# A change to a kernel

A Trainium2 kernel in Tile for eight cores. Each change is traced through the code before it is run; then its result is given, and at the end why.

## The inputs

From the reference program:

~~~python
D_MODEL = 2048
BATCH = 1
SEQ = 256
DEPTH = 1
CHUNK = 64
N_MEM = 256
MIX_WIDTH = D_MODEL
CONV_CH = MIX_WIDTH // 2
CONV_WIDTH = 31
SGU_CH = MIX_WIDTH - CONV_CH
SGU_GROUPS = 8
SGU_GROUP_DIM = SGU_CH // SGU_GROUPS
GMLP_CHUNK = 128
XA_HEADS = 4
XA_HEAD_DIM = D_MODEL // XA_HEADS
D_FF = 5632
MACARON_SCALE = 0.5
RMS_EPS = 1e-6
LN_EPS = 1e-5
kernel_name = "hybrid_conformer_conv_gmlp_macaron"
_drawn_inputs = setup_float32
def setup_float32(seed: int = 0) -> dict:
    key = jax.random.key(0)
    ks = jax.random.split(key, 32)
    L, D, F = DEPTH, D_MODEL, D_FF
    def nrm(k, shape, fan_in):
        return jax.random.normal(k, shape, jnp.float32) * (fan_in ** -0.5)
    def gain(k, shape):
        return 1.0 + 0.05 * jax.random.normal(k, shape, jnp.float32)
    def bias(k, shape, s=0.02):
        return s * jax.random.normal(k, shape, jnp.float32)
    return {
        "x": jax.random.normal(ks[0], (BATCH, SEQ, D), jnp.float32),
        "mem": jax.random.normal(ks[1], (BATCH, N_MEM, D), jnp.float32),
        "ffn1_norm": gain(ks[2], (L, D)),
        "ffn1_w_in": nrm(ks[3], (L, D, 2 * F), D),
        "ffn1_w_out": nrm(ks[4], (L, F, D), F),
        "mix_norm": gain(ks[5], (L, D)),
        "w_mix_in": nrm(ks[6], (L, D, 2 * CONV_CH + 2 * SGU_CH), D),
        "conv_w": nrm(ks[7], (L, CONV_WIDTH, CONV_CH), CONV_WIDTH),
        "conv_b": bias(ks[8], (L, CONV_CH)),
        "conv_ln_g": gain(ks[9], (L, CONV_CH)),
        "conv_ln_b": bias(ks[10], (L, CONV_CH)),
        "sgu_ln_g": gain(ks[11], (L, SGU_CH)),
        "sgu_ln_b": bias(ks[12], (L, SGU_CH)),
        "sgu_w": nrm(ks[13], (L, SGU_GROUPS, GMLP_CHUNK, GMLP_CHUNK), GMLP_CHUNK),
        "sgu_b": 1.0 + 0.1 * jax.random.normal(ks[14], (L, SGU_GROUPS, GMLP_CHUNK), jnp.float32),
        "out_norm_conv": gain(ks[15], (L, CONV_CH)),
        "out_norm_sgu": gain(ks[16], (L, SGU_CH)),
        "w_mix_out": nrm(ks[17], (L, MIX_WIDTH, D), MIX_WIDTH),
        "xattn_norm": gain(ks[18], (L, D)),
        "mem_norm": gain(ks[19], (L, D)),
        "w_q": nrm(ks[20], (L, D, D), D),
        "w_kv": nrm(ks[21], (L, D, 2 * D), D),
        "w_o": nrm(ks[22], (L, D, D), D),
        "ffn2_norm": gain(ks[23], (L, D)),
        "ffn2_w_in": nrm(ks[24], (L, D, 2 * F), D),
        "ffn2_w_out": nrm(ks[25], (L, F, D), F),
        "final_norm": gain(ks[26], (D,)),
    }
def setup_float32(seed=0):
    import zlib
    import numpy as np
    out = dict(_drawn_inputs(seed))
    spreads = {}
    factors = {'conv_b': 2.772,
     'conv_ln_b': 5.714,
     'sgu_ln_g': 3.541,
     'sgu_ln_b': 8.0,
     'xattn_norm': 8.0,
     'mem_norm': 8.0,
     'ffn2_norm': 3.941}
    for name, (base, spread) in spreads.items():
        noise = np.random.default_rng([zlib.crc32(name.encode()), seed]).standard_normal(out[name].shape)
        drawn = base * np.exp(spread * noise) if base else spread * noise
        out[name] = __import__('jax').numpy.asarray(drawn.astype(out[name].dtype))
    for name, factor in factors.items():
        out[name] = (out[name] * factor).astype(out[name].dtype)
    return out
def setup_inputs():
    return {k: jnp.asarray(v).astype(jnp.bfloat16) for k, v in setup_float32(0).items()}
~~~

## The kernel

This version passes the check below. Parts that the changes do not touch are left out, as marked.

~~~python
from contextlib import ExitStack, contextmanager
import concourse.bass as bass
import concourse.tile as tile
from concourse import mybir
from concourse.masks import make_identity
BF = mybir.dt.bfloat16
H = mybir.dt.float16
F32 = mybir.dt.float32
I32 = mybir.dt.int32
ALU = mybir.AluOpType
ACTF = mybir.ActivationFunctionType
AX = mybir.AxisListType
GROUPS = [list(range(8))]
ALL8 = ("core_a", "core_b", "hbm")
D = 2048
KT = 16
# ... lines 17 to 19 left out
def input_shard_spec():
    v = (None, ALL8)
    return {
# ... lines 23 to 35 left out
        "sgu_b": (None, ALL8, None),
        "out_norm_conv": v,
        "out_norm_sgu": v,
        "w_mix_out": (None, None, ALL8),
        "w_q": (None, None, ("core_a", "core_b")),
# ... lines 41 to 48 stand in the diff
        lat, pe, tmin = next(g)
        live.append([max(lat, tmin), prio, pe, g])
    t = 0.0
    while live:
        now = [x for x in live if x[0] <= t + 0.05]
# ... lines 54 to 64 stand in the diff
    nc = tc.nc
    V, A, G, T, S = nc.vector, nc.scalar, nc.gpsimd, nc.tensor, nc.sync
    ET = mybir.EngineType
    pid_s = S.partition_id()
    pid_v = V.partition_id()
    with ExitStack() as es:
        es.enter_context(nc.allow_non_contiguous_dma(reason="small vectors"))
        const = es.enter_context(tc.tile_pool(name="const", bufs=1))
        wpool = es.enter_context(tc.tile_pool(name="wpool", bufs=1))
        act = es.enter_context(tc.tile_pool(name="act", bufs=1))
        work = es.enter_context(tc.tile_pool(name="work", bufs=2))
# ... lines 76 to 92 stand in the diff
        S.dma_start(out=vec1[:], in_=ins["ffn1_norm"][0, :].rearrange("(k p) -> k p", p=128))
        xn_t = act.tile([128, 2, D], BF, name="xn", tag="natA")
        xn = [xn_t[:, 0, :], xn_t[:, 1, :]]
        load(xn[0], ins["x"][0, 0:128, :])
        idf = const.tile([128, 128], F32, name="idf")
        make_identity(nc, idf[:])
        idb = const.tile([128, 128], BF, name="idb")
        V.tensor_copy(out=idb[:], in_=idf[:])
        idh = const.tile([128, 128], H, name="idh")
        V.tensor_copy(out=idh[:], in_=idf[:])
        onesf = const.tile([128, 128], F32, name="onesf")
        V.memset(onesf[:], 1.0)
        onesb = const.tile([128, 128], BF, name="onesb")
# ... lines 106 to 108 left out
        vecs = const.tile([64, 128], BF, name="vecs")
        V.memset(vecs[:], 0.0)
        apad = const.tile([128, 30 + 256], H, name="apad")
        V.memset(apad[:, 0:30], 0.0)
        sel = const.tile([128, 64], F32, name="sel")
        V.tensor_copy(out=sel[:], in_=idf[:, bass.ds((pid_v % 2) * 64, 64)])
# ... lines 115 to 118 left out
        def ffn_loads(pre, w_in, w_out):
            wv = w_in[0].rearrange("(k p) f -> p k f", p=128)
            win, wout, todo = [], [], []
            def one_in(gu, c0, cn, off, kc):
                if len(win) <= kc:
                    win.append(wpool.tile([128, 8, 1408], BF, name=f"{pre}win{kc}", tag=f"win{kc}"))
                load(
                    win[kc][:, :, off : off + cn],
                    wv[:, kc * 8 : kc * 8 + 8, bass.ds(pid_s * FPC + (gu * 5632 + c0), cn)],
                )
            def one_out(k):
                kp = 128 if k < 5 else 64
                t = wpool.tile([128, D], BF, name=f"{pre}wout{k}", tag=f"wout{k}")
                if k == 5:
                    G.memset(t[64:128, :], 0.0)
                load(t[:kp, :], w_out[0, F0[k] : F0[k] + kp, :])
                wout.append(t)
            for (gu, c0, cn), off in zip(SEG, OFF):
                for kc in range(2):
                    todo.append(lambda gu=gu, c0=c0, cn=cn, off=off, kc=kc: one_in(gu, c0, cn, off, kc))
            for k in range(6):
                todo.append(lambda k=k: one_out(k))
            return win, wout, todo
        win1, wout1, todo = ffn_loads("f1", ins["ffn1_w_in"], ins["ffn1_w_out"])
        todo[0]()
        todo[1]()
        load(xn[1], ins["x"][0, 128:256, :])
# ... lines 146 to 148 left out
        for h in range(2):
            t = const.tile([128, 256], BF, name=f"xso{h}")
            S.dma_start(out=t[:], in_=ins["x"][0, h * 128 : (h + 1) * 128, bass.ds(pid_s * 256, 256)])
            xs_own.append(t)
        wmi = wpool.tile([128, KT, 4, 128], BF, name="wmi")
        wmiv = ins["w_mix_in"][0].rearrange("(k p) f -> p k f", p=128)
# ... lines 155 to 190 stand in the diff
            return vT[:, row[nm] + i : row[nm] + i + 1]
        def rpow(out, ss, scale, eps, n=1):
# ... lines 193 to 216 stand in the diff
            for nm, (shape, tag) in bufs.items():
                ex[nm] = act.tile(shape, H, name=nm, tag=tag)
            with tc.collective(
                replica_groups=GROUPS, shared_outs=[ex[n][:] for n in bufs], sems=len(bufs), stream=stream
            ) as c:
# ... lines 222 to 235 stand in the diff
        def off_g(f):
            return f * 128 if f < 2 else 640 + (f - 2) * 128
        def off_u(f):
            return 256 + f * 128 if f < 2 else 1024 + (f - 2) * 128
        def new_hid():
            hid = work.tile([128, 6, 128], H, name="hid")
            V.memset(hid[64:128, 5, :], 0.0)
            return hid
        def hid_evac(hid, f, gp, up, Rb):
            n = 128 if f < 5 else 64
            g = work.tile([128, 128], F32, name="ff_g", tag="w512", bufs=8)
            V.tensor_tensor(g[:n, :], gp, Rb[:n, :], ALU.mult)
            u = work.tile([128, 128], F32, name="ff_u", tag="w512", bufs=8)
            V.tensor_tensor(u[:n, :], up, Rb[:n, :], ALU.mult)
            th = work.tile([128, 128], F32, name="ff_th", tag="w512", bufs=8)
            A.activation(th[:n, :], g[:n, :], ACTF.Tanh, scale=0.5)
            V.tensor_tensor(u[:n, :], g[:n, :], u[:n, :], ALU.mult)
            V.scalar_tensor_tensor(hid[:n, f, :], th[:n, :], 1.0, u[:n, :], ALU.add, ALU.mult)
        def ffn_tile(win, xk, Rb, hid, f):
            ps = psA.tile([128, 2, 128], F32, name="ffps", tag="a")
            if f < 5:
                in_mm(win, xk, ps[:, 0, :], off_g(f))
                in_mm(win, xk, ps[:, 1, :], off_u(f))
                hid_evac(hid, f, ps[:, 0, :], ps[:, 1, :], Rb)
            else:
                in_mm(win, xk, ps[:, 0, :], 512)
                hid_evac(hid, f, ps[64:128, 0, :], ps[0:64, 0, :], Rb)
        def out_T(wout, hid, send, q):
            ps = psA.tile([128, 4, 128], F32, name="fops", tag="a")
            for c in range(4):
# ... lines 266 to 277 stand in the diff
            V.tensor_tensor(t1[:], r[:, 0:4, :], r[:, 4:8, :], ALU.add)
            t2 = work.tile([128, 2, 256], H, name="s8b", tag="w1k", bufs=5)
            V.tensor_tensor(t2[:], t1[:, 0:2, :], t1[:, 2:4, :], ALU.add)
            t3 = work.tile([128, 256], F32, name="s8c", tag="w1k", bufs=5)
            V.tensor_tensor(t3[:], t2[:, 0, :], t2[:, 1, :], ALU.add)
            return t3
        def x_pay(x, gname):
            pay = work.tile([128, 258], H, name="xpay", tag="pay", bufs=3)
            sq = work.tile([128, 2, 128], BF, name="xsq", tag="w512", bufs=8)
            A.activation(sq[:], x[:], ACTF.Square)
            for c in range(2):
                V.tensor_scalar(pay[:, c * 128 : c * 128 + 128], x[:, c, :], gcol(gname, c), None, ALU.mult)
            return pay, sq
        def x_send(pay, sq, nm):
# ... lines 292 to 299 stand in the diff
            V.tensor_reduce(out=st[:], in_=v, axis=AX.X, op=ALU.add)
            return st
        def bcast_rows(cols, n):
            dg = work.tile([128, 2, 128], F32, name="bdg", tag="w1k", bufs=5)
            for i in range(n):
                V.tensor_scalar(dg[:, i, :], idf[:], cols[:, i : i + 1], None, ALU.mult)
            ps = psB.tile([128, 2, 128], F32, name="bps", tag="s")
            T.matmul(ps[:, 0:n, :], onesf[:], dg[:, 0:n, :], start=True, stop=True)
            return ps
        def recv_x(nm):
            st = recv_stat(nm, 256, 1)
            r = work.tile([128, 1], F32, name="rx")
            rpow(r[:], st[:], 1.0 / D, RMS_EPS)
            e = ex[nm]
# ... lines 314 to 316 left out
        def rb_of(r):
            ps = bcast_rows(r, 1)
            Rb = work.tile([128, 128], F32, name="Rb")
            A.copy(Rb[:], ps[:, 0, :])
            return Rb
        x1, x2, x3, x3n, Rx, hid1, xres = {}, {}, {}, {}, {}, {}, {}
        xT = act.tile([128, KT, 256], H, name="xT", tag="xT")
        g1T = const.tile([128, 16], F32, name="g1T")
        gch = const.tile([128, 1], F32, name="gch")
        diag = const.tile([128, 31, 128], BF, name="diag")
# ... lines 327 to 333 stand in the diff
            r0 = 0
            for nm, src, n in [
                ("mem", ins["mem_norm"][0, :], 16),
                ("mix", ins["mix_norm"][0, :], 2),
                ("xattn", ins["xattn_norm"][0, :], 2),
                ("ffn2", ins["ffn2_norm"][0, :], 2),
                ("gconv", ins["out_norm_conv"][0, :], 1),
                ("gsgu", ins["out_norm_sgu"][0, :], 1),
            ]:
                G.dma_start(out=vecs[r0 : r0 + n, :], in_=src.rearrange("(k p) -> k p", p=128))
                row[nm] = r0
                r0 += n
            G.dma_start(out=vecs[r0 : r0 + 31, :], in_=ins["conv_w"][0, :, :])
            row["convw"] = r0
            def bload(nm, src, n):
                t = const.tile([128, n], BF, name=nm)
                G.dma_start(out=t[:], in_=src.partition_broadcast(128))
                w[nm] = t
            w["sw"] = const.tile([128, 128], BF, name="sw")
            G.dma_start(out=w["sw"][:], in_=ins["sgu_w"][0, 0, :, :])
            for nm, src in [("cb", ins["conv_b"][:, :]), ("sb", ins["sgu_b"][0, :, :])]:
                w[nm] = const.tile([128, 128], BF, name=nm)
                G.memset(w[nm][:], 0.0)
                G.dma_start(out=w[nm][0:1, :], in_=src)
            bload("clg", ins["conv_ln_g"][0, :], 128)
            bload("clb", ins["conv_ln_b"][0, :], 128)
            bload("slg", ins["sgu_ln_g"][0, :], 128)
            bload("slb", ins["sgu_ln_b"][0, :], 128)
            bload("gfin", ins["final_norm"][:], 256)
        def late_consts():
            pv = psB.tile([128, 64], BF, name="pv", tag="s")
# ... lines 365 to 371 left out
        def residuals():
            for h in range(2):
                pt = psB.tile([128, 2, 128], BF, name="xrp", tag="s")
# ... lines 375 to 382 left out
        def ffn1():
            yield (0, 0.3, 0)
            pv1 = psB.tile([128, 16], BF, name="pv1", tag="s")
            T.transpose(pv1[:], vec1[:], idb[0:16, 0:16])
            V.tensor_copy(out=g1T[:], in_=pv1[:])
            rr = work.tile([128, 2], F32, name="xrr")
            for h in range(2):
                hid1[h] = new_hid()
            ps = {}
            def gates(h, fs):
                for f in fs:
                    ps[h, f] = psA.tile([128, 2, 128], F32, name="ffps", tag="a")
                    in_mm(win1, xk1(h), ps[h, f][:, 0, :], off_g(f))
            def ups(h, fs):
                for f in fs:
                    in_mm(win1, xk1(h), ps[h, f][:, 1, :], off_u(f))
                    hid_evac(hid1[h], f, ps[h, f][:, 0, :], ps[h, f][:, 1, :], Rx[h])
            transpose_g(xn[0], g1T, xT, 0)
            row_ss(xn[0], rr[:, 0:1])
            gates(0, (0, 1))
            transpose_g(xn[1], g1T, xT, 1)
            row_ss(xn[1], rr[:, 1:2])
            small_loads()
            gates(1, (0, 1))
            for h in range(2):
                Rx[h] = rb_of(rr[:, h : h + 1])
            ups(0, (0, 1))
            ups(1, (0, 1))
            gates(0, (2, 3, 4))
            for h in range(2):
                ffn_tile(win1, xk1(h), Rx[h], hid1[h], 5)
            late_consts()
            ups(0, (2, 3, 4))
            diags(0, 31)
            for h, f in ((1, 2), (1, 3), (1, 4)):
# ... lines 418 to 428 stand in the diff
        def chain(h, ready):
            yield (0, 0, ready)
            t3 = sum8(f"rs1_{h}")
            x = act.tile([128, 2, 128], F32, name=f"x1_{h}", tag=f"x{h}", bufs=2)
            V.scalar_tensor_tensor(x[:].rearrange("p c t -> p (c t)"), t3[:], 0.25, xres[h][:].rearrange("p c t -> p (c t)"), ALU.mult, ALU.add)
            x1[h] = x
            pay, sq = x_pay(x, "mix")
            yield (2.2, 0.1, 0)
            x_send(pay, sq, f"e2_{h}")
            yield (HOP + 0.8, 2.1, 0)
            xk, r = recv_x(f"e2_{h}")
            pg = psA.tile([128, 2, 128], F32, name="mig", tag="a")
            for b in (1, 0):
                for k in range(KT):
                    T.matmul(pg[:, b, :], wmi[:, k, b, :], xk(k), start=(k == 0), stop=(k == KT - 1))
            Rb = rb_of(r)
            t = work.tile([128, 2, 128], F32, name="mi_t", tag="w1k", bufs=5)
            V.tensor_tensor(t[:], pg[:], Rb[:].unsqueeze(1).to_broadcast([128, 2, 128]), ALU.mult)
            th = work.tile([128, 128], F32, name="mi_th", tag="w512", bufs=8)
            A.activation(th[:], t[:, 1, :], ACTF.Tanh, scale=0.5)
            V.scalar_tensor_tensor(apad[:, 30 + h * 128 : 30 + h * 128 + 128], th[:], 1.0, t[:, 0, :], ALU.add, ALU.mult)
            yield (0, 2.1, 0)
            pu = psA.tile([128, 2, 128], F32, name="miu", tag="a")
            for k in range(KT):
                T.matmul(pu[:, 0, :], xk(k), wmi[:, k, 3, :], start=(k == 0), stop=(k == KT - 1))
            for k in range(KT):
                T.matmul(pu[:, 1, :], wmi[:, k, 2, :], xk(k), start=(k == 0), stop=(k == KT - 1))
            st = work.tile([128, 4], F32, name="mi_st")
            vs = work.tile([128, 128], F32, name="mi_vs")
            A.activation(vs[:], pu[:, 0, :], ACTF.Gelu, scale=r[:], accum_out=st[:, 2:3])
            jk = work.tile([128, 128], F32, name="mi_jk", tag="w512", bufs=8)
            A.activation(jk[:], vs[:], ACTF.Square, accum_out=st[:, 3:4])
            us = work.tile([128, 128], F32, name="mi_us")
            V.tensor_tensor(us[:], pu[:, 1, :], Rb[:], ALU.mult)
            A.activation(us[:], us[:], ACTF.Gelu)
            yield (0.1, 2.1, 0)
            pc = psB.tile([128, 128], F32, name="cps", tag="s")
            T.matmul(pc[:], onesb[:], w["cb"][:], start=True, stop=False)
            for k in range(31):
                T.matmul(pc[:], apad[:, h * 128 + k : h * 128 + k + 128], diag[:, k, :], start=False, stop=(k == 30))
# ... lines 469 to 476 stand in the diff
            V.tensor_scalar(mv[:].rearrange("p a b -> p (a b)"), s4[:], 1.0 / 1024, None, ALU.mult)
            mu = mv[:, :, 0]
            var = work.tile([128, 2], F32, name="mm_var")
            V.tensor_tensor(var[:], mu, mu, ALU.mult)
            V.tensor_tensor(var[:], mv[:, :, 1], var[:], ALU.subtract)
            rs = work.tile([128, 2], F32, name="mm_rs")
            rpow(rs[:], var[:], 1.0, LN_EPS, 2)
            pay = work.tile([128, 260], H, name="ypay", tag="pay", bufs=3)
            vn = work.tile([128, 128], F32, name="mm_vn", tag="w512", bufs=8)
            V.tensor_scalar(vn[:], vs[:], mv[:, 1, 0:1], rs[:, 1:2], ALU.subtract, ALU.mult)
            V.tensor_tensor(vn[:], vn[:], w["slg"][:], ALU.mult)
            vb = work.tile([128, 128], H, name="mm_vb", tag="w512", bufs=8)
            V.tensor_tensor(vb[:], vn[:], w["slb"][:], ALU.add)
            yield (1.9, 0.2, 0)
            pm = psB.tile([128, 128], F32, name="mmps", tag="s")
            T.matmul(pm[:], onesb[:], w["sb"][:], start=True, stop=False)
            T.matmul(pm[:], vb[:], swT[:], start=False, stop=True)
            yb = work.tile([128, 128], F32, name="mm_yb", tag="w512", bufs=8)
            V.tensor_tensor(yb[:], pm[:], us[:], ALU.mult)
            sq = work.tile([128, 128], BF, name="mm_sq", tag="w512", bufs=8)
            A.activation(sq[:], yb[:], ACTF.Square)
            V.tensor_scalar(pay[:, 128:256], yb[:], gcol("gsgu", 0), None, ALU.mult)
            sst = work.tile([128, 2], F32, name="mm_ss")
            z = work.tile([128, 128], F32, name="mm_z", tag="w512", bufs=8)
            V.tensor_scalar(z[:], cs[:], mv[:, 0, 0:1], rs[:, 0:1], ALU.subtract, ALU.mult)
            V.tensor_tensor(z[:], z[:], w["clg"][:], ALU.mult)
            V.tensor_tensor(z[:], z[:], w["clb"][:], ALU.add)
            th = work.tile([128, 128], F32, name="mm_th", tag="w512", bufs=8)
            A.activation(th[:], z[:], ACTF.Tanh, scale=0.5)
            y2 = work.tile([128, 128], H, name="mm_y2", tag="w512", bufs=8)
            V.scalar_tensor_tensor(y2[:], th[:], 1.0, z[:], ALU.add, ALU.mult)
            jk = work.tile([128, 128], F32, name="mi_jk", tag="w512", bufs=8)
            A.activation(jk[:], y2[:], ACTF.Square, scale=0.5, accum_out=sst[:, 0:1])
            yield (1.6, 0.2, 0)
            pss = psB.tile([128, 1], F32, name="ssps", tag="s")
            T.matmul(pss[:], sq[:], onesb[:, 0:1], start=True, stop=True)
            pt = psB.tile([128, 128], H, name="mmpt", tag="s")
# ... lines 514 to 521 stand in the diff
            r = work.tile([128, 2], F32, name="mo_r")
            rpow(r[:], st[:], 1.0 / 1024, RMS_EPS, 2)
            ps = psA.tile([128, 2, 2, 128], F32, name="mops", tag="a")
# ... lines 525 to 531 stand in the diff
            t = work.tile([128, 2, 2, 128], F32, name="mo_t", tag="w2k")
            for c in range(2):
                V.tensor_tensor(t[:, c, :, :], ps[:, c, :, :], Rb[:], ALU.mult)
            x = act.tile([128, 2, 128], F32, name=f"x2_{h}", tag=f"x{h}", bufs=2)
            V.tensor_tensor(x[:], t[:, :, 0, :], t[:, :, 1, :], ALU.add)
            V.tensor_tensor(x[:], x[:], x1[h][:], ALU.add)
            x2[h] = x
            pay, sq = x_pay(x, "xattn")
            yield (2.6, 0.1, 0)
            x_send(pay, sq, f"e5_{h}")
            yield (HOP + 0.5, 2.2, 0)
            nm = f"e5_{h}"
            e = ex[nm]
            xq = work.tile([128, KT, 64], H, name="xq", tag="w2k")
            src = e[:, :, 0:256].rearrange("p r (j t) -> p r j t", j=2)
            for j in range(2):
                V.tensor_copy(out=xq[:].rearrange("p (r j) t -> p r j t", j=2)[:, :, j, :], in_=src[:, :, j, bass.ds((pid_v % 2) * 64, 64)])
            st = recv_stat(nm, 256, 1)
            psq = psA.tile([128, 4, 64], F32, name="atq", tag="a")
# ... lines 551 to 557 stand in the diff
            V.tensor_copy(out=qT[:], in_=psq[:])
            r = work.tile([64, 1], F32, name="at_r")
            rpow(r[:], ps1[:], 512.0 / D, 512.0 * RMS_EPS)
            yield (0.5, 0.4, 0)
            if "kown" not in w:
                w["kown"] = True
                h2 = (pid_v // 2) * 2
                V.tensor_copy(out=kown[:].rearrange("p (a b) m -> p a (b m)", a=2), in_=ex["ek"][:, bass.ds(h2, 2), :])
            pss = psB.tile([64, 256], F32, name="atps", tag="s")
            for dt in range(4):
                T.matmul(pss[:], qT[:, dt, :], kown[:, dt, :], start=(dt == 0), stop=(dt == 3))
# ... lines 569 to 571 left out
            V.tensor_scalar(nb[:], mx[:], r[:], -1.0, ALU.mult, ALU.mult)
            ee = work.tile([64, 256], F32, name="at_e", tag="w1k", bufs=5)
            sm = work.tile([64, 1], F32, name="at_sm")
            A.activation(ee[:], pss[:], ACTF.Exp, bias=nb[:], scale=r[:], accum_out=sm[:])
            rc = work.tile([64, 1], F32, name="at_rc")
            V.reciprocal(out=rc[:], in_=sm[:])
            P = work.tile([64, 256], H, name="at_P", tag="w512", bufs=8)
            V.tensor_scalar(P[:], ee[:], rc[:], None, ALU.mult)
            yield (2.2, 0.2, 0)
            pt = psB.tile([128, 2, 64], H, name="atpt", tag="s")
# ... lines 582 to 589 stand in the diff
            e = ex[f"e6_{h}"][:].rearrange("p (hh tq) (mt t) -> p hh tq mt t", tq=2, mt=2)
            ps = psA.tile([128, 2, 128], F32, name="aops", tag="a")
            for c in range(2):
                i = 0
                for hh in range(4):
                    for mt in range(2):
                        T.matmul(ps[:, c, :], Bt[:, hh * 2 + mt, c * 128 : c * 128 + 128], e[:, hh, :, mt, :], start=(i == 0), stop=(i == 7))
                        i += 1
            x = act.tile([128, 2, 128], F32, name=f"x3_{h}", tag=f"x{h}", bufs=2)
            V.tensor_tensor(x[:], ps[:], x2[h][:], ALU.add)
            x3[h] = x
            pay, sq = x_pay(x, "ffn2")
            yield (1.0, 0.2, 0)
            x_send(pay, sq, f"e7_{h}")
            pt = psB.tile([128, 2, 128], F32, name="x3p", tag="s")
            for c in range(2):
                T.transpose(pt[:, c, :], x[:, c, :], idf[:])
# ... lines 607 to 613 stand in the diff
                yield (0, 2.1 if f < 5 else 1.1, 0)
                if f == 0:
                    Rb2 = rb_of(r)
                ffn_tile(win2, xk, Rb2, hid, f)
            if h == 0:
                while not w.get("inB"):
# ... lines 620 to 630 stand in the diff
            V.scalar_tensor_tensor(x4[:], t3[:], 0.25, x3n[h][:], ALU.mult, ALU.add)
            pay = work.tile([128, 258], H, name="fpay", tag="pay", bufs=3)
            jk = work.tile([128, 256], BF, name="fjk", tag="w512", bufs=8)
# ... lines 634 to 641 stand in the diff
            rpow(r[:], st[:], 1.0 / D, RMS_EPS)
# ... lines 643 to 672 stand in the diff
                yield (1.0, 1.0, 0)
            vall = ex["ev"][:].rearrange("p r (d m) -> p r d m", d=2)
            for hh in range(4):
                ps = psA.tile([128, 2, 256], F32, name="Bps", tag="a")
                for mt in range(2):
                    i = 0
                    for R in (2 * hh, 2 * hh + 1):
                        for dt in range(2):
                            T.matmul(ps[:, mt, :], vall[:, R, dt, mt * 128 : mt * 128 + 128], w["wo"][:, R * 2 + dt, :], start=(i == 0), stop=(i == 3))
                            i += 1
                A.copy(Bt[:, hh * 2 : hh * 2 + 2, :], ps[:])
# ... lines 684 to 707 stand in the diff
                "rs1_1": ([128, 8, 256], "s1"),
                "e2_0": ([128, 8, 258], "s2"),
# ... lines 710 to 719 stand in the diff
                "e5_1": ([128, 8, 258], "s1"),
                "e7_0": ([128, 8, 258], "s2"),
                "e6_1": ([128, 8, 128], "u1"),
                "e7_1": ([128, 8, 258], "s3"),
            }),
# ... lines 725 to 732 left out
        def ensure(nm):
            while nm not in ex:
                if open_ctx:
                    open_ctx.pop().__exit__(None, None, None)
                stream, bufs = SCHED.pop(0)
                c = phase(stream, bufs)
                c.__enter__()
# ... lines 740 to 749 stand in the diff
~~~

## The check

Each version is built for the chip and then run in the instruction-level simulator with its race detector on. The run must end, and the outputs must be finite and agree with the reference within bounds. A version can fail by a data race, a semaphore race, a deadlock, NaN or inf, wrong values, a read of memory that it has not written, or a refusal by the build. The simulator fills memory that was never written with NaN and refuses most reads of bytes that still belong to an earlier tile. Tile gives a tile its slot at its first write; tiles of one tag take their slots in the order in which the code first writes them, while other ready work may be reordered; a deadlock over slots is found when the kernel is built.

## Change 1, to the kernel above

~~~diff
--- before.py
+++ after.py
@@ -41,8 +41,25 @@
         "w_o": (None, None, ALL8),
     }
 HOP, HOP3, HOP6 = 3.6, 2.0, 2.6
-DEPTH2 = 2
-T0 = 10.0
+BEHIND = {
+    "rs1_0": 3,
+    "rs1_1": 0,
+    "e2_0": 3,
+    "e2_1": 2,
+    "e3_0": 2,
+    "e3_1": 0,
+    "e4_0": 4,
+    "ek": 0,
+    "ev": 0,
+    "e5_0": 2,
+    "e4_1": 1,
+    "e6_0": 1,
+    "e5_1": 1,
+    "e7_0": 4,
+    "e6_1": 0,
+    "e7_1": 20,
+}
+T0, TK, TV = 10.0, 17.0, 21.0
 def run_steps(threads):
     live = []
     for prio, g in threads:
@@ -54,11 +71,13 @@
         if not now:
             t = min(x[0] for x in live)
             continue
-        x = min(now, key=lambda z: (z[1], z[0]))
+        x = min(now, key=lambda z: (0 if z[2] < 0.25 else z[1], z[0]))
         t += x[2]
         try:
-            lat, pe, tmin = next(x[3])
+            lat, pe, tmin, *prio = next(x[3])
             x[0], x[2] = max(t + lat, tmin), pe
+            if prio:
+                x[1] = prio[0]
         except StopIteration:
             live.remove(x)
 def kernel(tc, ins, outs):
@@ -76,17 +95,19 @@
         psA = es.enter_context(tc.tile_pool(name="psA", bufs=5, space=bass.MemoryType.PSUM))
         psB = es.enter_context(tc.tile_pool(name="psB", bufs=3, space=bass.MemoryType.PSUM))
         loads = []
-        depth = [3]
+        depth = [2]
         queue = []
+        gate = [None]
+        def after(i, on, why):
+            tc.add_manual_dep(
+                i.ins, on.ins.name, mybir.DependencyInfo(mybir.DependencyClass.Sync, mybir.DependencyReason.DATA), reason=why
+            )
         def load(out, in_):
             i = S.dma_start(out=out, in_=in_)
-            if len(loads) >= depth[0]:
-                tc.add_manual_dep(
-                    i.ins,
-                    loads[-depth[0]].ins.name,
-                    mybir.DependencyInfo(mybir.DependencyClass.Sync, mybir.DependencyReason.DATA),
-                    reason="pace loads",
-                )
+            if gate[0] is not None:
+                after(i, gate[0], "behind a send")
+            elif len(loads) >= depth[0]:
+                after(i, loads[-depth[0]], "pace loads")
             loads.append(i)
             return i
         vec1 = const.tile([16, 128], BF, name="vec1")
@@ -155,36 +176,34 @@
         for b in (1, 0, 2, 3):
             load(wmi[:, :, b, :], wmiv[:, :, bass.ds(pid_s * 128 + b * 1024, 128)])
         wkvv = ins["w_kv"][0].rearrange("(k p) f -> p k f", p=128)
-        def load_mem():
-            t = act.tile([128, 2, D], BF, name="memn", tag="natA")
-            for h in range(2):
-                load(t[:, h, :], ins["mem"][0, h * 128 : (h + 1) * 128, :])
-            return [t[:, 0, :], t[:, 1, :]]
-        def load_16(v, tag, nm):
-            t = wpool.tile([128, KT, 256], BF, name=nm, tag=tag)
+        def get(nm, shape, tag, dt=BF):
+            if nm not in w:
+                w[nm] = wpool.tile(shape, dt, name=nm, tag=tag)
+            return w[nm]
+        def q_mem(h):
+            if "memn" not in w:
+                w["memn"] = act.tile([128, 2, D], BF, name="memn", tag="natA")
+            load(w["memn"][:, h, :], ins["mem"][0, h * 128 : (h + 1) * 128, :])
+        def q_16(nm, tag, v, c):
+            load(get(nm, [128, KT, 256], tag)[:, c * 8 : c * 8 + 8, :], v[:, c * 8 : c * 8 + 8, :])
+        def q_mo(b):
+            v = ins["w_mix_out"][0].rearrange("(k p) f -> p k f", p=128)
+            load(get(f"wmo{b}", [128, 8, 256], f"wout{4+b}")[:], v[:, b * 8 : b * 8 + 8, :])
+        def q_q(c):
+            wqv = ins["w_q"][0].rearrange("(k p) f -> p k f", p=128)
+            load(get(f"wq{c}", [128, 4, 512], f"wout{c}")[:], wqv[:, c * 4 : c * 4 + 4, :])
+        wov = ins["w_o"][0].rearrange("(k p) f -> p k f", p=128)
+        w = {}
+        def two(fn, *a):
             for c in range(2):
-                load(t[:, c * 8 : c * 8 + 8, :], v[:, c * 8 : c * 8 + 8, :])
-            return t
-        def load_kv(b):
-            return load_16(wkvv[:, :, bass.ds(pid_s * 256 + b * 2048, 256)], f"wk{b}", f"wkv{b}")
-        def load_wo():
-            return load_16(ins["w_o"][0].rearrange("(k p) f -> p k f", p=128), "wk0", "wo")
-        def load_mo():
-            v = ins["w_mix_out"][0].rearrange("(k p) f -> p k f", p=128)
-            r = []
-            for b in range(2):
-                t = wpool.tile([128, 8, 256], BF, name=f"wmo{b}", tag=f"wout{4+b}")
-                load(t[:], v[:, b * 8 : b * 8 + 8, :])
-                r.append(t)
-            return r
-        def load_q():
-            wqv = ins["w_q"][0].rearrange("(k p) f -> p k f", p=128)
-            r = []
-            for c in range(4):
-                t = wpool.tile([128, 4, 512], BF, name=f"wq{c}", tag=f"wout{c}")
-                load(t[:], wqv[:, c * 4 : c * 4 + 4, :])
-                r.append(t)
-            return r
+                queue.append(lambda c=c: fn(*a, c))
+        two(q_mem)
+        two(q_16, "wk", "wk0", wkvv[:, :, bass.ds(pid_s * 256, 256)])
+        two(q_16, "wv", "wk1", wkvv[:, :, bass.ds(pid_s * 256 + 2048, 256)])
+        two(q_mo)
+        for c in range(4):
+            queue.append(lambda c=c: q_q(c))
+        two(q_16, "wo", "wk0", wov)
         vT = const.tile([128, 64], F32, name="vT")
         row = {}
         def gcol(nm, i):
@@ -193,24 +212,27 @@
             p = ss.shape[0]
             V.tensor_scalar(out, ss, scale, eps, ALU.mult, ALU.add)
             G.tensor_tensor(out, out, mhalf[0:p, 0:n], ALU.pow)
+        def transpose_q(src, gT, dst, h, q):
+            pt = psB.tile([128, 4, 128], BF, name="npt", tag="s")
+            for j in range(4):
+                T.transpose(pt[:, j, :], src[:, (q * 4 + j) * 128 : (q * 4 + j + 1) * 128], idb[:])
+            if q % 2 == 0:
+                gb = gT[:, q * 4 : q * 4 + 4].unsqueeze(2).to_broadcast([128, 4, 128])
+                V.tensor_tensor(dst[:, q * 4 : q * 4 + 4, h * 128 : (h + 1) * 128], pt[:], gb, ALU.mult)
+            else:
+                for j in range(4):
+                    k = q * 4 + j
+                    A.activation(dst[:, k, h * 128 : (h + 1) * 128], pt[:, j, :], ACTF.Copy, scale=gT[:, k : k + 1])
         def transpose_g(src, gT, dst, h):
             for q in range(4):
-                pt = psB.tile([128, 4, 128], BF, name="npt", tag="s")
-                for j in range(4):
-                    T.transpose(pt[:, j, :], src[:, (q * 4 + j) * 128 : (q * 4 + j + 1) * 128], idb[:])
-                if q % 2 == 0:
-                    gb = gT[:, q * 4 : q * 4 + 4].unsqueeze(2).to_broadcast([128, 4, 128])
-                    V.tensor_tensor(dst[:, q * 4 : q * 4 + 4, h * 128 : (h + 1) * 128], pt[:], gb, ALU.mult)
-                else:
-                    for j in range(4):
-                        k = q * 4 + j
-                        A.activation(dst[:, k, h * 128 : (h + 1) * 128], pt[:, j, :], ACTF.Copy, scale=gT[:, k : k + 1])
+                transpose_q(src, gT, dst, h, q)
         def row_ss(src, r):
             jk = work.tile([128, D], BF, name="nxs", tag="big")
             ss = work.tile([128, 1], F32, name="nss")
             A.activation(jk[:], src, ACTF.Square, accum_out=ss[:])
             rpow(r, ss[:], 1.0 / D, RMS_EPS)
         ex, sem = {}, {}
+        sent = set()
         cur = [None]
         @contextmanager
         def phase(stream, bufs):
@@ -222,14 +244,21 @@
                 sem.update(zip(bufs, c.sems))
                 cur[0] = c
                 yield
-        def gather(nm, src):
+        def send(nm, src, last, pattern):
             ensure(nm)
-            inc = cur[0].remote_dma_broadcast_einops(ex[nm][:].bitcast(I32), src.bitcast(I32), remote_sem=sem[nm], repeat="R p f -> S p R f")
+            inc = cur[0].remote_dma_broadcast_einops(ex[nm][:].bitcast(I32), src.bitcast(I32), remote_sem=sem[nm], **pattern)
             cur[0].wait_inc(sem[nm], inc, acquire=[ex[nm][:]])
-        def a2a(nm, src):
-            ensure(nm)
-            inc = cur[0].remote_dma_broadcast_einops(ex[nm][:].bitcast(I32), src.bitcast(I32), remote_sem=sem[nm], rearrange="R p S f -> S p R f")
-            cur[0].wait_inc(sem[nm], inc, acquire=[ex[nm][:]])
+            sent.add(nm)
+            gate[0] = last
+            for i in range(min(BEHIND.get(nm, 0), len(queue))):
+                if i == 4:
+                    gate[0] = None
+                queue.pop(0)()
+            gate[0] = None
+        def gather(nm, src, last):
+            send(nm, src, last, {"repeat": "R p f -> S p R f"})
+        def a2a(nm, src, last):
+            send(nm, src, last, {"rearrange": "R p S f -> S p R f"})
         def in_mm(win, xk, ps, off):
             for k in range(KT):
                 T.matmul(ps, win[k // 8][:, k % 8, off : off + 128], xk(k), start=(k == 0), stop=(k == KT - 1))
@@ -266,12 +295,12 @@
                 ct = q * 4 + c
                 for k in range(6):
                     T.matmul(ps[:, c, :], wout[k][:, ct * 128 : ct * 128 + 128], hid[:, k, :], start=(k == 0), stop=(k == 5))
-            A.copy(send[:, q * 4 : q * 4 + 4, :], ps[:])
+            return A.copy(send[:, q * 4 : q * 4 + 4, :], ps[:])
         def out_N(wout, hid, send, q):
             ps = psA.tile([128, 512], F32, name="fops2", tag="a")
             for k in range(6):
                 T.matmul(ps[:], hid[:, k, :], wout[k][:, q * 512 : q * 512 + 512], start=(k == 0), stop=(k == 5))
-            A.copy(send[:, q * 512 : q * 512 + 512], ps[:])
+            return A.copy(send[:, q * 512 : q * 512 + 512], ps[:])
         def sum8(nm):
             r = ex[nm]
             t1 = work.tile([128, 4, 256], H, name="s8a", tag="w2k")
@@ -292,8 +321,8 @@
             ps = psB.tile([128, 1], F32, name="ssps", tag="s")
             for c in range(2):
                 T.matmul(ps[:], sq[:, c, :], onesb[:, 0:1], start=(c == 0), stop=(c == 1))
-            V.tensor_copy(out=pay[:, 256:258].bitcast(F32), in_=ps[:])
-            gather(nm, pay[:])
+            last = V.tensor_copy(out=pay[:, 256:258].bitcast(F32), in_=ps[:])
+            gather(nm, pay[:], last)
         def recv_stat(nm, c0, n):
             st = work.tile([128, n], F32, name=f"rst{n}")
             v = ex[nm][:, :, c0 : c0 + 2 * n].bitcast(F32).rearrange("p r s -> p s r")
@@ -327,7 +356,6 @@
         swT = const.tile([128, 128], BF, name="swT")
         kown = const.tile([128, 4, 256], H, name="kown")
         Bt = const.tile([128, 8, 256], H, name="Bt")
-        w = {}
         def xk1(h):
             return lambda k: xT[:, k, h * 128 : (h + 1) * 128]
         def small_loads():
@@ -418,11 +446,11 @@
                 ffn_tile(win1, xk1(h), Rx[h], hid1[h], f)
             residuals()
             for h in range(2):
-                send = work.tile([128, 16, 128], H, name="rs_send", tag="big")
+                snd = work.tile([128, 16, 128], H, name="rs_send", tag="big")
                 for q in range(4):
                     yield (0, 1.6, 0)
-                    out_T(wout1, hid1[h], send, q)
-                a2a(f"rs1_{h}", send[:].rearrange("p (s c) t -> p s (c t)", s=8))
+                    last = out_T(wout1, hid1[h], snd, q)
+                a2a(f"rs1_{h}", snd[:].rearrange("p (s c) t -> p s (c t)", s=8), last)
             w["ffn1"] = True
             yield (0, 0, 0)
         mixst = {}
@@ -469,8 +497,10 @@
             cs = work.tile([128, 128], F32, name="mi_cs")
             A.activation(cs[:], pc[:], ACTF.Identity, accum_out=st[:, 0:1])
             jk2 = work.tile([128, 128], F32, name="mi_jk", tag="w512", bufs=8)
-            A.activation(jk2[:], cs[:], ACTF.Square, accum_out=st[:, 1:2])
-            gather(f"e3_{h}", st[:].bitcast(H))
+            last = A.activation(jk2[:], cs[:], ACTF.Square, accum_out=st[:, 1:2])
+            while h == 1 and not w.get("ev_sent"):
+                yield (0.3, 0, 0)
+            gather(f"e3_{h}", st[:].bitcast(H), last)
             yield (HOP3 + 0.8, 0, 0)
             s4 = recv_stat(f"e3_{h}", 0, 4)
             mv = work.tile([128, 2, 2], F32, name="mm_mv")
@@ -514,8 +544,8 @@
             T.transpose(pt[:], y2[:], idh[:])
             V.tensor_scalar(pay[:, 0:128], pt[:], gch[:], None, ALU.mult)
             V.tensor_copy(out=sst[:, 1:2], in_=pss[:])
-            V.tensor_copy(out=pay[:, 256:260].bitcast(F32), in_=sst[:])
-            gather(f"e4_{h}", pay[:])
+            last = V.tensor_copy(out=pay[:, 256:260].bitcast(F32), in_=sst[:])
+            gather(f"e4_{h}", pay[:], last)
             yield (HOP + 0.3, 2.1, 0)
             e = ex[f"e4_{h}"]
             st = recv_stat(f"e4_{h}", 256, 2)
@@ -525,7 +555,7 @@
             for c in range(2):
                 for b in range(2):
                     for R in range(8):
-                        T.matmul(ps[:, c, b, :], w["wmo"][b][:, R, c * 128 : c * 128 + 128], e[:, R, b * 128 : b * 128 + 128], start=(R == 0), stop=(R == 7))
+                        T.matmul(ps[:, c, b, :], w[f"wmo{b}"][:, R, c * 128 : c * 128 + 128], e[:, R, b * 128 : b * 128 + 128], start=(R == 0), stop=(R == 7))
             pb = bcast_rows(r, 2)
             Rb = work.tile([128, 2, 128], F32, name="mo_Rb", tag="w1k", bufs=5)
             A.copy(Rb[:], pb[:])
@@ -551,7 +581,7 @@
             for dt in range(4):
                 for k in range(KT):
                     w["q%d" % h] = True
-                    T.matmul(psq[:, dt, :], w["wq"][k // 4][:, k % 4, dt * 128 : dt * 128 + 128], xq[:, k, :], start=(k == 0), stop=(k == KT - 1))
+                    T.matmul(psq[:, dt, :], w[f"wq{k // 4}"][:, k % 4, dt * 128 : dt * 128 + 128], xq[:, k, :], start=(k == 0), stop=(k == KT - 1))
             ps1 = psB.tile([64, 1], F32, name="atp1", tag="s")
             T.matmul(ps1[:], sel[:], st[:], start=True, stop=True)
             qT = work.tile([128, 4, 64], H, name="qT", tag="w512", bufs=8)
@@ -582,8 +612,8 @@
             for mt in range(2):
                 T.transpose(pt[:, mt, :], P[:, mt * 128 : mt * 128 + 128], idh[0:64, 0:64])
             pay = work.tile([128, 128], H, name="ppay", tag="pay", bufs=3)
-            V.tensor_copy(out=pay[:], in_=pt[:].rearrange("p a b -> p (a b)"))
-            gather(f"e6_{h}", pay[:])
+            last = V.tensor_copy(out=pay[:], in_=pt[:].rearrange("p a b -> p (a b)"))
+            gather(f"e6_{h}", pay[:], last)
             yield (HOP6 + 0.3, 1.1, 0)
             while not w.get("B"):
                 yield (1.0, 0, 0)
@@ -607,7 +637,7 @@
             t = act.tile([128, 256], F32, name=f"x3n_{h}")
             A.copy(t[:], pt[:].rearrange("p c t -> p (c t)"))
             x3n[h] = t
-            yield (HOP + 0.3, 0.1, 0)
+            yield (HOP + 0.3, 0.1, 0, 5 + h)
             xk, r = recv_x(f"e7_{h}")
             hid = new_hid()
             for f in (0, 1, 5, 2, 3, 4):
@@ -620,11 +650,11 @@
                     yield (0.5, 0, 0)
             else:
                 w["inB"] = True
-            send = work.tile([128, D], H, name="rs_send", tag="big")
+            snd = work.tile([128, D], H, name="rs_send", tag="big")
             for q in range(4):
                 yield (0.2, 1.6, 0)
-                out_N(wout2, hid, send, q)
-            a2a(f"rs2_{h}", send[:].rearrange("p (s c) -> p s c", s=8))
+                last = out_N(wout2, hid, snd, q)
+            a2a(f"rs2_{h}", snd[:].rearrange("p (s c) -> p s c", s=8), last)
             yield (HOP + 0.5, 0, 0)
             t3 = sum8(f"rs2_{h}")
             x4 = work.tile([128, 256], F32, name="x4", tag="w1k", bufs=5)
@@ -634,8 +664,8 @@
             ss = work.tile([128, 1], F32, name="fss")
             A.activation(jk[:], x4[:], ACTF.Square, accum_out=ss[:])
             V.tensor_tensor(pay[:, 0:256], x4[:], w["gfin"][:], ALU.mult)
-            V.tensor_copy(out=pay[:, 256:258].bitcast(F32), in_=ss[:])
-            gather(f"e9_{h}", pay[:])
+            last = V.tensor_copy(out=pay[:, 256:258].bitcast(F32), in_=ss[:])
+            gather(f"e9_{h}", pay[:], last)
             yield (HOP + 2.0, 0, 0)
             st = recv_stat(f"e9_{h}", 256, 1)
             r = work.tile([128, 1], F32, name="fr")
@@ -643,30 +673,36 @@
             o = work.tile([128, 8, 256], BF, name="fo", tag="big")
             V.tensor_scalar(o[:], ex[f"e9_{h}"][:, :, 0:256], r[:], None, ALU.mult)
             S.dma_start(out=outs[0][0, h * 128 : (h + 1) * 128, :], in_=o[:].rearrange("p r c -> p (r c)"))
-        def kv_mm(wk_, ps, dt):
-            for k in range(KT):
+        def kv_mm(wk_, ps, dt, c):
+            for k in range(c * 8, c * 8 + 8):
                 T.matmul(ps[:, dt, :], wk_[:, k, dt * 128 : dt * 128 + 128], w["memT"][:, k, :], start=(k == 0), stop=(k == KT - 1))
         def memory():
-            yield (0, 2.2, 15)
+            yield (0, 0.3, 12)
             w["memT"] = act.tile([128, KT, 256], H, name="memT", tag="xT")
             rm = work.tile([128, 2], F32, name="mrr")
             for h in range(2):
-                transpose_g(w["memn"][h], vT[:, row["mem"] : row["mem"] + 16], w["memT"], h)
-                row_ss(w["memn"][h], rm[:, h : h + 1])
-            pb = bcast_rows(rm, 2)
-            Rm = work.tile([128, 256], F32, name="Rm", tag="Rm", bufs=1)
-            A.copy(Rm[:], pb[:].rearrange("p a t -> p (a t)"))
+                for q in range(4):
+                    transpose_q(w["memn"][:, h, :], vT[:, row["mem"] : row["mem"] + 16], w["memT"], h, q)
+                    yield (0.5, 0.3, 0)
             for b, nm in ((0, "ek"), (1, "ev")):
                 ps = psA.tile([128, 2, 256], F32, name="kvps", tag="a")
                 for dt in range(2):
-                    yield (0, 2.1, 0)
-                    kv_mm(w["wk"] if b == 0 else w["wv"], ps, dt)
+                    for c in range(2):
+                        yield (0, 1.05, TK if b == 0 else TV)
+                        if b == 0 and c == 0:
+                            row_ss(w["memn"][:, dt, :], rm[:, dt : dt + 1])
+                        kv_mm(w["wk"] if b == 0 else w["wv"], ps, dt, c)
+                if b == 0:
+                    yield (0, 0.5, 0)
+                    pb = bcast_rows(rm, 2)
+                    Rm = work.tile([128, 256], F32, name="Rm", tag="Rm", bufs=1)
+                    A.copy(Rm[:], pb[:].rearrange("p a t -> p (a t)"))
                 t = work.tile([128, 2, 256], H, name="kvt")
-                V.tensor_tensor(t[:], ps[:], Rm[:].unsqueeze(1).to_broadcast([128, 2, 256]), ALU.mult)
+                w[nm + "l"] = V.tensor_tensor(t[:], ps[:], Rm[:].unsqueeze(1).to_broadcast([128, 2, 256]), ALU.mult)
                 w[nm] = t
-                if b == 0:
-                    w["wo"] = load_wo()
-            w["kv_done"] = True
+            while "e4_0" not in sent:
+                yield (0.3, 0, 0)
+            ensure("ek")
         def make_B():
             yield (0, 1.0, 41)
             while not w.get("ev_sent"):
@@ -684,24 +720,6 @@
                 if hh < 3:
                     yield (0, 1.0, 0)
             w["B"] = True
-        def loader():
-            yield (0, 0, 1)
-            depth[0] = DEPTH2
-            w["memn"] = load_mem()
-            w["wk"] = load_kv(0)
-            w["wv"] = load_kv(1)
-            while not w.get("ffn1"):
-                yield (0.5, 0, 0)
-            w["wmo"] = load_mo()
-            w["wq"] = load_q()
-            while "wo" not in w:
-                yield (0.5, 0, 0)
-            for f in todo2[0:8]:
-                f()
-            while not w.get("q1"):
-                yield (0.5, 0, 0)
-            for f in todo2[8:]:
-                f()
         SCHED = [
             ("p1", {
                 "rs1_0": ([128, 8, 256], "s0"),
@@ -710,10 +728,10 @@
                 "e2_1": ([128, 8, 258], "s3"),
                 "e3_0": ([128, 8, 8], "t0"),
                 "e4_0": ([128, 8, 260], "s4"),
-                "e3_1": ([128, 8, 8], "t1"),
             }),
             ("kv", {"ek": ([128, 8, 512], "natA"), "ev": ([128, 8, 512], "xT")}),
             ("p2", {
+                "e3_1": ([128, 8, 8], "t1"),
                 "e5_0": ([128, 8, 258], "s5"),
                 "e4_1": ([128, 8, 260], "s0"),
                 "e6_0": ([128, 8, 128], "u0"),
@@ -740,10 +758,11 @@
                 open_ctx.append(c)
                 if stream == "kv":
                     for n in ("ek", "ev"):
-                        gather(n, w[n][:].rearrange("p d m -> p (d m)"))
+                        gather(n, w[n][:].rearrange("p d m -> p (d m)"), w[n + "l"])
                     w["ev_sent"] = True
         win2, wout2, todo2 = ffn_loads("f2", ins["ffn2_w_in"], ins["ffn2_w_out"])
+        queue += todo2
         ensure("rs1_0")
         with tc.manual_schedule():
-            run_steps([(3, ffn1()), (0, chain(0, T0)), (1, chain(1, T0 + 6.6)), (4, memory()), (4, make_B()), (2, loader())])
+            run_steps([(3, ffn1()), (0, chain(0, T0)), (2, chain(1, T0 + 6.6)), (1, memory()), (4, make_B())] )
             open_ctx.pop().__exit__(None, None, None)
~~~

### Trace

1. The diff, hunk by hunk.
- `BEHIND`, `T0, TK, TV`: number of queued loads issued behind each send; start times.
- `run_steps`: steps with pe < 0.25 get key 0; a fourth yielded value resets priority.
- `load`/`gate`/`after`: sync edge to a send's last producer, else pacing at depth 2.
- `get`, `q_mem`, `q_16`, `q_mo`, `q_q`, `two`: loads become closures in `queue`; tags natA, wk0, wk1, wout0..5 unchanged.
- `transpose_q`: split out of `transpose_g`, tag "s".
- `send`: broadcast, `wait_inc`, `sent`, then pops.
- `out_T`, `out_N`, `x_send`, `ffn1`, `chain`: producer instructions passed as `last`; `send` renamed `snd`.
- `chain`: e3_1 waits for `ev_sent`; new priority 5 + h; `w[f"wmo{b}"]`, `w[f"wq{k // 4}"]`.
- `memory`: transposes and kv matmuls split; `ensure("ek")` at its end.
- `loader` removed; e3_1 moved from p1 to p2; `queue += todo2`.

2. Queue contents. They are mem 2, wk 2, wv 2, wmo 2, wq 4, wo 2, which is 14, then todo2. `SEG` is left out. The offsets 0, 256, 512, 640, 1024 and the old `todo2[0:8]` fit four segments (256 + 320 + 448 + 384 = 1408), hence 8 win loads and 6 wout loads. Pops: rs1_0 takes mem0, mem1, wk0; e2_0 takes wk1, wv0, wv1; e2_1 takes both wmo; e3_0 takes wq0, wq1; e4_0 takes wq2, wq3, wo0, wo1. That uses exactly 14. Then e5_0 2, e4_1 1, e6_0 1, e7_0 4, e5_1 1: nine; e7_1 takes the rest. The ninth is `one_out(0)`, tag wout0.

3. Schedule by hand, first part. ffn1 starts at 0, its large step costs 0.3, and the four `out_T` end at 6.7: rs1_0 is sent. Two more steps reach 9.9; 10 is not within 9.95, so a third reaches 11.5. chain0 then runs `sum8` and is due at 13.7. ffn1 ends at 13.1 with rs1_1. memory takes its first transpose to 13.4. chain0 sends e2_0 at 13.8 and is due at 18.2. memory issues transposes until 18.2; chain1 starts at 16.6. Is memn written before these transposes? Yes: both halves were popped at rs1_0. xT and the old natA tile have all their readers issued in ffn1, so memT and memn can take those slots.

4. Middle part. chain0 reaches 20.3; chain1 (0.1, key 0, due 18.8) sends e2_1 at 20.4; chain0 reaches 22.5; memory's last transpose ends at 22.8; chain0 convolves to 24.9 and sends e3_0. memory reaches 25.2, then K pieces end at 26.25, 27.3, 28.35 and 29.4. V pieces end at 30.95, 32.2 and 33.25. chain0 sends e4_0 at 33.45. Could the wo load take tag wk0 while wk has unwritten readers? The last K matmul is written at 29.4, before 33.45, so that order holds.

5. Last V piece: 34.5. `while "e4_0" not in sent` is already false, so `ensure("ek")` closes p1. Every p1 name (rs1_0, rs1_1, e2_0, e2_1, e3_0, e4_0) has been sent by then. ek takes natA: memn's readers (transposes, `row_ss`) are written. ev takes xT: memT's last reader is the V matmul just written. `w["ek"]`, `w["ev"]`, `w["ekl"]` and `w["evl"]` exist before the kv gathers use them.

6. Does p2 open over buffers still to be read? It reuses s0, s1, s2, s3. chain1 reads e2_1 (s3) at 36.6 and 38.7. chain0 works to 40.8. chain1 convolves to 42.9, finds `ev_sent`, and e3_1 opens p2. All readers of rs1_0, rs1_1, e2_0 and e2_1 are already written. e4_0 sits in s4, which p2 does not take.

7. Can the polling loops spin without end? `yield (0.3, 0, 0)` moves the ready time 0.3 past t, so other threads are picked in between. The `inB` loop of chain0 polls the same way and chain1, at priority 2, reaches `w["inB"] = True`.

8. Late part. make_B takes 43.9, 45.0, 46.0, 47.0; wo was popped at e4_0. e5_0 goes at 44.0, e4_1 at 50.5, e6_0 at 53.6, e7_0 at 58.8, e5_1 at about 59.2. Win loads one to eight are therefore written by 58.8, before chain0 reads win2 after 62.7. The remaining wout loads follow e7_1, which chain1 sends before setting `inB`; chain0's `out_N` waits for that.

9. The ninth pop. At 59.2, behind e5_1, `load(t[:kp, :], ...)` first writes the new wout0 tile. The old holder is wq0, and chain1's reader `T.matmul(psq[:, dt, :], w[f"wq{k // 4}"]...` is written only at about 63. The removed loader guarded this with `while not w.get("q1")`. Does a cycle arise? The load stands on the sync queue and waits for wq0's release. The release needs chain1's matmuls, which need xq, thus e5_1. In `send` the broadcast and `wait_inc` of e5_1 come before the pop. Between 59.2 and those matmuls no send is written: chain0 only runs `ffn_tile`, on win loads issued earlier. The printed code puts nothing these matmuls need behind the load on the sync queue. If other engines proceed past a waiting load, wq0 is released and the load follows. If `manual_schedule` takes strictly the written order over all engines, this is a slot deadlock; that code is not printed.

10. Gates. `after(i, gate[0], ...)` points to an instruction written earlier, so no edge goes backward. For e7_1, loads from `i == 4` fall back to `loads[-2]`, also earlier.

11. PSUM. kvps holds dt 0 and dt 1, 512 fp32, one bank. The dt 0 group runs k 0..15 across two pieces before the start at dt 1. The Trainium skill's PSUM page states that `first_mm` clears the bits of the whole bank over the written quadrants, not data; dt 0 is finished by then, so its sums stay.

12. Other new names. `row_ss` fills rm for dt 0 and dt 1 before `bcast_rows(rm, 2)`; Rm is written before both kvt multiplies. `w` is defined before its users and not reset later. `last` is bound at each call: `out_T` and `out_N` return the copy, the others assign it. The new gates only swap a load's pacing edge for one to a send's last producer; payload shapes and semaphore increments keep their form.

13. Weighing. Data order, slot order and contents close for every other moved load. The riskiest new access is the f2 wout0 load over wq0; it closes by `cur[0].wait_inc(...)` standing before `queue.pop(0)()`, provided only the sync queue waits. The forecast is a pass, with a build-time slot deadlock as the main alternative.

Verdict before the run: it passes the check (chance of passing: 66 in 100).

### Result

The version passed the check.

## Why change 1 passed

A near version read memory that it had not written, or went out of bounds:

~~~text
concourse.bass_interp.WorkerFailure: Worker process crashed during simulation: 1 (exit code 1), 2 (exit code 1), 3 (exit code 1), 4 (exit code 1), 5 (exit code 1), 6 (exit code 1), 7 (exit code 1), 8 (exit code 1)
Worker 1 raised RuntimeError: Attempt to read data for sbuf tensor f2win0_1627 (id: 189) accessed memory that's potentially conflicting with
- f1win0_142 (line 143, id: 17)
(The other workers' errors are in this exception's `raised`,
~~~

From that version to this one (the hunks that bear on the fault; 10 others are left out):

~~~diff
--- before.py
+++ after.py
@@ -56,6 +56,6 @@
     "e6_0": 1,
     "e5_1": 1,
-    "e7_0": 1,
-    "e6_1": 1,
+    "e7_0": 4,
+    "e6_1": 0,
     "e7_1": 20,
 }
~~~

The likeliest break is chain 0's second feed-forward reading columns of `win2` that no load has been written for. Each `f2win` tile is filled by four column loads. A column not yet loaded still holds `f1win` bytes, and the check refuses reading it.

`todo2` begins with eight win loads, four column segments for each of two tiles; `SEG` is left out, but the offsets fit. The mem-to-wo loads use 14 pops, as many as the sends through e4_0 take. Here e5_0, e4_1, e6_0 and e7_0 pop 2 + 1 + 1 + 4 = 8, all by 58.8; the first tile is written at 64.9. The line that holds is `"e7_0": 4`.

In the near version, with `"e7_0": 1` and `"e6_1": 1`, only seven loads precede e7_1. By the steps printed here, tile `f == 2` is written at 72.8 and e6_1 is sent at 73.0, so six (2 + 1 + 1 + 1 + 1) precede that tile; the near version's own priorities are not printed. Tile `f == 2` then reads the up columns from 1024 of the first half tile, unloaded. That fits the message: a read of `f2win0_1627` conflicting with `f1win0_142`. The seventh load would have filled the last columns of `f2win0`, so the name in the message agrees with six. The exact column is not in the message.

On a chip. No chip run of this version is shown, and a pass in the simulator leaves that open.

The trace in hindsight. Step 8 decided it: eight win loads written by 58.8, before chain 0 reads `win2`. Step 9's "written only at about 63" is false: chain 1 is ready at 63.3, but chain 0's first tile runs to 64.9, so the 2.2 step ends at 67.1. Still no send falls between. Step 13's "it closes by `cur[0].wait_inc(...)`" is false: that call only declares a count and holds no engine. The load waits for wq0's release, and nothing that chain 1's query matmuls need is written behind it on the sync queue. Step 7's "chain1, at priority 2" is false: `yield (HOP + 0.3, 0.1, 0, 5 + h)` sets chain 1 to priority 6 before it reaches `w["inB"] = True`; it still gets its turns, because chain 0's poll makes chain 0 ready only 0.5 later. The pass settles the slot-deadlock doubt of steps 9 and 13. Step 2's segment widths rest on left-out `SEG`, step 9's doubt on unprinted `manual_schedule`.

To carry over. When weight loads are queued behind sends, sum the pops written before the first consumer and compare them with the loads that fill every column of its tile, since a partly loaded tile still holds the earlier tile's bytes.
